# A change to a kernel

A Trainium2 kernel in Tile. Each change is traced through the code before it is run; then its result is given, and at the end why.

## The inputs

From the reference program:

~~~python
D_MODEL = 1024
BATCH = 1
SEQ = 512
DEPTH = 2
CTX_LEN = 256
GRID_W = 64
A_WIDTH = 512
A_GROUPS = 4
CHUNK = 128
B_HEADS = 8
B_QK_DIM = 64
B_V_DIM = 2 * B_QK_DIM
B_WIDTH = B_HEADS * B_V_DIM
QK_COLS = 2 * B_HEADS * B_QK_DIM
Q_BLOCK = 128
ROPE_THETA = 10000.0
C_WIDTH = 512
CONV_W = 3
N_BRANCH = 3
D_FF = 2816
EPS = 1e-6
A_U = 0
A_V = A_U + A_WIDTH
B_Q = A_V + A_WIDTH
B_K = B_Q + QK_COLS
B_V = B_K + QK_COLS
C_IN = B_V + B_WIDTH
GATE = C_IN + 3 * C_WIDTH
IN_COLS = GATE + N_BRANCH * D_MODEL
kernel_name = 'hybrid_sgu_diffattn_shortconv_dit'
_drawn_inputs = setup_inputs
def setup_inputs(seed: int = 0) -> dict:
    key = jax.random.key(seed)
    ks = jax.random.split(key, 32)
    D = D_MODEL
    def nrm(k, shape, scale):
        return jax.random.normal(k, shape, jnp.float32) * scale
    return {
        'x': nrm(ks[0], (BATCH, SEQ, D), 1.0),
        'c': nrm(ks[1], (BATCH, D), 1.0),
        'ctx': nrm(ks[2], (BATCH, CTX_LEN, D), 1.0),
        'c_ctx': nrm(ks[3], (D,), 1.0),
        'ada_w': nrm(ks[4], (DEPTH, D, 6 * D), 0.5 * D ** -0.5),
        'ada_b': nrm(ks[5], (DEPTH, 6 * D), 0.02),
        'norm1_g': 1.0 + nrm(ks[6], (DEPTH, D), 0.02),
        'norm2_g': 1.0 + nrm(ks[7], (DEPTH, D), 0.02),
        'w_in': nrm(ks[8], (DEPTH, D, IN_COLS), D ** -0.5),
        'sgu_ln_g': 1.0 + nrm(ks[9], (DEPTH, A_WIDTH), 0.02),
        'sgu_w': nrm(ks[10], (DEPTH, A_GROUPS, CHUNK, CHUNK), CHUNK ** -0.5),
        'sgu_b': 1.0 + nrm(ks[11], (DEPTH, A_GROUPS, CHUNK), 0.02),
        'q_norm_g': 1.0 + nrm(ks[12], (DEPTH, B_QK_DIM), 0.02),
        'k_norm_g': 1.0 + nrm(ks[13], (DEPTH, B_QK_DIM), 0.02),
        'lam_q1': nrm(ks[14], (DEPTH, B_QK_DIM), 0.1),
        'lam_k1': nrm(ks[15], (DEPTH, B_QK_DIM), 0.1),
        'lam_q2': nrm(ks[16], (DEPTH, B_QK_DIM), 0.1),
        'lam_k2': nrm(ks[17], (DEPTH, B_QK_DIM), 0.1),
        'subln_g': 1.0 + nrm(ks[18], (DEPTH, B_V_DIM), 0.02),
        'conv_w': nrm(ks[19], (DEPTH, CONV_W, C_WIDTH), CONV_W ** -0.5),
        'w_br_a': nrm(ks[20], (DEPTH, A_WIDTH, D), A_WIDTH ** -0.5),
        'w_br_b': nrm(ks[21], (DEPTH, B_WIDTH, D), B_WIDTH ** -0.5),
        'w_br_c': nrm(ks[22], (DEPTH, C_WIDTH, D), C_WIDTH ** -0.5),
        'w_out': nrm(ks[23], (DEPTH, D, D), D ** -0.5),
        'ffn_up': nrm(ks[24], (DEPTH, D, 2 * D_FF), D ** -0.5),
        'ffn_conv_w': nrm(ks[25], (DEPTH, CONV_W, 2 * D_FF), CONV_W ** -0.5),
        'ffn_conv_b': nrm(ks[26], (DEPTH, 2 * D_FF), 0.02),
        'ffn_down': nrm(ks[27], (DEPTH, D_FF, D), D_FF ** -0.5),
    }
def setup_inputs(seed=0):
    import zlib
    import numpy as np
    out = dict(_drawn_inputs(seed))
    spreads = {}
    factors = {'norm1_g': 4.613,
     'norm2_g': 17.838,
     'sgu_ln_g': 50.845,
     'sgu_b': 50.054,
     'q_norm_g': 32.15,
     'k_norm_g': 27.687,
     'lam_q1': 3.558,
     'lam_k1': 11.266,
     'lam_q2': 3.613,
     'lam_k2': 4.852,
     'subln_g': 200.0,
     'ffn_conv_b': 21.031}
    for name, (base, spread) in spreads.items():
        noise = np.random.default_rng([zlib.crc32(name.encode()), seed]).standard_normal(out[name].shape)
        drawn = base * np.exp(spread * noise) if base else spread * noise
        out[name] = __import__('jax').numpy.asarray(drawn.astype(out[name].dtype))
    for name, factor in factors.items():
        out[name] = (out[name] * factor).astype(out[name].dtype)
    return out
~~~

## The kernel

This version passes the check below. Parts that the changes do not touch are left out, as marked.

~~~python
import math
from contextlib import ExitStack
from itertools import islice
import numpy as np
import concourse.bass as bass
import concourse.tile as tile
from concourse import mybir
from concourse.masks import make_identity
F32 = mybir.dt.float32
F32R = mybir.dt.float32r
I32 = mybir.dt.int32
AF = mybir.ActivationFunctionType
ALU = mybir.AluOpType
AX = mybir.AxisListType
PSUM = bass.MemoryType.PSUM
DRAM = bass.MemoryType.DRAM
NL, NC, T, D = 512, 256, 768, 1024
NH, QD, VD = 8, 64, 128
FF = 2816
NFT = FF // 128
EPS = 1e-6
GROUPS = [(0, 8), (8, 16), (16, 22)]
C_U, C_VS, C_Q, C_K, C_V, C_C, C_G = 0, 512, 1024, 2048, 3072, 4096, 5632
PC_ADAB, PC_N1, PC_N2, PC_CW, PC_FW, PC_FB, PC_SUB, PC_LNG = 0, 48, 56, 64, 76, 208, 252, 253
# ... lines 25 to 33 stand in the diff
        act.sort(key=lambda e: e[1] / e[2])
        e = act[0]
        try:
            e[1] += next(e[0])
        except StopIteration:
            act.remove(e)
class Stream:
    def __init__(self, nc, dram, pool, rbufs, sbufs):
        self.nc, self.dram, self.pool = nc, dram, pool
        self.rbufs, self.sbufs = rbufs, sbufs
        self.lo_eng = nc.vector
        self.keys, self.loaded, self.split = [], 0, 0
        self.raw, self.hl = {}, {}
    def load_to(self, n):
        n = min(n, N_HALF)
        while self.loaded < n:
            i = self.loaded
            t = self.pool.tile([128, 1024], F32, tag="wraw", bufs=self.rbufs, name="wraw")
            self.nc.sync.dma_start(t, self.dram[i])
            self.raw[i] = t
            self.loaded += 1
    def split_to(self, n):
        n = min(n, N_HALF)
        while self.split < n:
            i = self.split
            self.load_to(i + 1)
            raw = self.raw.pop(i)
            hi = self.pool.tile([128, 1024], F32R, tag="whi", bufs=self.sbufs, name="whi")
            lo = self.pool.tile([128, 1024], F32R, tag="wlo", bufs=self.sbufs, name="wlo")
            self.nc.scalar.copy(hi, raw)
# ... lines 64 to 74 stand in the diff
        self.split_to(i)
        self.load_to(i + self.rbufs)
class Raw:
    def __init__(self, nc, dram, pool, bufs):
        self.nc, self.dram, self.pool, self.bufs, self.limit = nc, dram, pool, bufs, 0
        self.keys, self.loaded, self.raw = [], 0, {}
    def load_to(self, n):
        while self.loaded < min(n, self.limit):
            i = self.loaded
            t = self.pool.tile([128, 512], F32, tag="araw", bufs=self.bufs, name="araw")
            self.eng.dma_start(t, self.dram[i])
            self.raw[i] = t
            self.loaded += 1
    def start(self, pool, chunks, bufs, eng):
        self.eng = eng
        self.pool, self.bufs = pool, bufs
        self.limit = len(self.keys) + 8 * chunks
        self.load_to(len(self.keys) + min(bufs, 2))
    def take(self, *key):
        i = len(self.keys)
        self.keys.append(key)
        self.load_to(i + 1)
        return self.raw.pop(i)
# ... lines 98 to 104 stand in the diff
        t = pool.tile([128, n], F32, tag=tag + "t", bufs=1, name="rst")
        nv = pool.tile([128, n], F32, tag=tag + "n", bufs=1, name="rsn")
        self.rsqrt_in(y, v, t, nv)
        return y
    def rsqrt_in(self, y, v, t, nv):
        nc = self.nc
        nc.vector.tensor_scalar(y.bitcast(I32), v.bitcast(I32), 1, None, ALU.logical_shift_right)
        nc.vector.tensor_scalar(y.bitcast(I32), y.bitcast(I32), -1, 0x5F3759DF, ALU.mult, ALU.add)
        nc.vector.tensor_scalar(nv, v, -0.5, None, ALU.mult)
        for _ in range(3):
# ... lines 115 to 120 left out
    def gemm(self, w, ks, xs, segs, pss, c0=0, first=True, last=True):
        nc = self.nc
        hi, lo = w
        n = len(ks)
        for i, k in enumerate(ks):
            hh = hi[:, (c0 + k) * 128:(c0 + k + 1) * 128]
            hl = lo[:, (c0 + k) * 128:(c0 + k + 1) * 128]
            xh, xl = xs[k]
            st, sp = first and i == 0, last and i == n - 1
            for (o, m, _), ps in zip(segs, pss):
                nc.tensor.matmul(ps[:, :m], lhsT=hh, rhs=xh[:, o:o + m], start=st, stop=False)
                nc.tensor.matmul(ps[:, :m], lhsT=hh, rhs=xl[:, o:o + m], start=False, stop=False)
# ... lines 133 to 138 stand in the diff
        self.gemm(w, ks or list(range(8)), xs or self.h, segs, pss, c0)
        if ahead:
            self.ws.ahead()
            self.flush()
        return pss
    def flush(self):
# ... lines 145 to 197 stand in the diff
        b0 = 24 * which
        res = []
        for s in range(2):
            a = self.small.tile([128, 8], F32, tag=f"A{s}", bufs=2, name="acol")
# ... lines 202 to 269 stand in the diff
        nc.gpsimd.dma_start(rl[:, 0:RW_N], self.d["rows"][l:l + 1, :].to_broadcast([128, RW_N]))
        cs = self.slots.tile([128, T], F32, tag="A6", name="cs")[:, 0:512].rearrange("p (i b c) -> p i b c", i=2, b=4)
        nc.gpsimd.dma_start(cs, self.d["rope"])
        return rl, cs
    def attn_setup(self, l, pool, rl, cs):
        nc = self.nc
# ... lines 276 to 297 left out
    def qk_proj(self, l, h, pool, st):
# ... lines 299 to 308 left out
        for b in range(6 if l == 0 else 4):
            ps = self.mm.tile([128, 512], F32, tag="mm", name="mm")
            for k in range(8):
                hi, lo = (wa, wb)[k // 4]
                c = (k % 4) * 256
                hh, hl = self.h[k]
# ... lines 315 to 327 left out
            ps = self.mm.tile([128, 512], F32, tag="mm", name="mm")
# ... lines 329 to 341 left out
            pt = self.mm.tile([128, 512], F32, tag="mm", name="mmT")
# ... lines 343 to 379 left out
        ks = pool.tile([128, 4, 128], F32R, tag="ks", bufs=2, name="ks")
# ... lines 381 to 383 left out
    def qk_tr(self, l, h, pool, st):
# ... lines 385 to 389 left out
        for c in range(3):
            qs, ks = st.pop(("rope", c))
            t0 = c * 256
            for v in range(3):
                if v < 2 and c == 2 and l == 1:
                    continue
                pt = self.mm.tile([128, 512], F32R, tag="mm", name="mmT")
# ... lines 397 to 414 left out
        for o, m, _ in ((0, 512, 0), (512, 256, 1)):
            ps = self.mm.tile([128, 512], F32, tag="mm", name="mm")
# ... lines 417 to 425 left out
    def v_tr(self, l, h, pool, st):
# ... lines 427 to 431 left out
        for b0, nb in ((0, 4), (4, 2)):
            pt = self.mm.tile([128, 512], F32, tag="mm", name="mmT")
            for b in range(nb):
                nc.tensor.transpose(pt[:, b * 128:(b + 1) * 128], zv[:, (b0 + b) * 128:(b0 + b + 1) * 128], self.ident)
            pv = pt[:, :nb * 128].rearrange("p (b e) -> p b e", b=nb)
            nc.scalar.copy(vh[:, b0:b0 + nb, :], pv)
            nc.vector.tensor_tensor(vl[:, b0:b0 + nb, :], pv, vh[:, b0:b0 + nb, :].bitcast(F32), ALU.subtract)
            yield 430
    def c_fill(self, l, pool, scr):
        nc = self.nc
        segs = self.segs
# ... lines 443 to 448 stand in the diff
                for q in range(4):
                    self.gemm(w, [2 * q, 2 * q + 1], self.h, ((o, m, 0),), (ps,), first=(q == 0), last=(q == 3))
                    if q == 3:
                        if o == segs[-1][0]:
                            self.ws.ahead()
                        evac(o, m, ps)
                    yield 2.6 * m
        def mul(dst):
# ... lines 457 to 468 stand in the diff
        nc = self.nc
        mn = self.small.tile([128, 2], F32, tag="mn", bufs=2, name="mn")
        sm = self.small.tile([128, 2], F32, tag="sm", bufs=2, name="sm")
        p, ss = [], []
        for a in range(2):
            if a == 0 or nk > 512:
                s = self.sp.tile([128, 1024], F32, tag="S", name="S")
# ... lines 476 to 484 left out
        for a in range(2):
            if nk > 256:
                nc.vector.tensor_reduce(mn[:, a:a + 1], ss[a], AX.X, ALU.min)
            if self.np % 3 < 2:
                pa = self.slots.tile([128, T], F32, tag=f"B{3 + 2 * (self.np % 3) + a}", name="pa")
            else:
                pa = pool.tile([128, T], F32, tag=f"p{a}", bufs=1, name="pa")
# ... lines 492 to 505 left out
    def to_at(self, st, a, nk, j, pool):
# ... lines 507 to 510 left out
        for b0 in range(0, nk // 128, 4):
            nb = min(4, nk // 128 - b0)
            pt = self.mm.tile([128, 512], F32, tag="mm", name="mmT")
            for b in range(nb):
                nc.tensor.transpose(pt[:, b * 128:(b + 1) * 128], a[:, (b0 + b) * 128:(b0 + b + 1) * 128], self.ident)
            pv = pt[:, :nb * 128].rearrange("p (b e) -> p b e", b=nb)
# ... lines 517 to 520 left out
    def av(self, st, kt0, nkt, yb, t0):
        nc = self.nc
        po = self.mm.tile([128, 512], F32, tag="mm", name="mmT")
# ... lines 524 to 529 left out
    def attn(self, l, h, pool, st):
        yb = self.slots.tile([128, T], F32, tag=f"A{h}", name="yb")
        self.yb[h] = yb
        seq = [(0, 0, T), (128, 0, T), (256, 0, T), (384, 0, T)]
        if l == 0:
            seq += [(512, 512, NC), (640, 512, NC)]
        n = len(seq)
        sc, am = {}, {}
        for i in range(n + 4):
            if i >= 4 and (i - 4) % 2:
                tt, kk, nn = seq[i - 4]
                self.av(st, kk // 128, nn // 128, yb, tt - 128)
                yield 1000
            if 0 <= i - 3 < n:
                self.to_at(st, am.pop(i - 3), seq[i - 3][2], (i - 3) % 2, pool)
                yield 700
            if i < n:
                sc[i] = self.scores(pool, st, *seq[i])
            if 0 <= i - 1 < n:
                am[i - 1] = self.combine(*sc.pop(i - 1))
            yield 1300
    def subln(self, l, pool):
        nc = self.nc
        segs = self.segs
        nb = sum(s[1] for s in segs) // 128
# ... lines 555 to 560 left out
            q = self.slots.tile([128, T], F32, tag=("B6", "B7")[h % 2], name="ssq")
# ... lines 562 to 569 left out
        pss = [self.ad.tile([128, 512], F32, tag="ad", name="ssum") for _ in segs]
# ... lines 571 to 578 left out
        v, y, t, nv = [pool.tile([128, T], F32, tag="yk", name="srs") for _ in range(4)]
        for (o, m, _), ps in zip(segs, pss):
# ... lines 581 to 589 left out
                ps = self.mm.tile([128, 512], F32, tag="mm", name="mm")
# ... lines 591 to 595 left out
    def conv(self, dst, src, w, bias, segs, srcs=None):
        nc = self.nc
        for i, (o, m, _) in enumerate(segs):
            s = src[:, o:o + m] if srcs is None else srcs[i][:, :m]
            if bias is None:
                nc.scalar.activation(dst[:, o:o + m], s, AF.Identity, scale=w[1])
            else:
                nc.scalar.activation(dst[:, o:o + m], s, AF.Identity, scale=w[1], bias=bias)
            nc.vector.scalar_tensor_tensor(dst[:, o + 1:o + m], s[:, :m - 1], w[0], dst[:, o + 1:o + m],
                                           ALU.mult, ALU.add)
            nc.vector.scalar_tensor_tensor(dst[:, o:o + m - 1], s[:, 1:], w[2], dst[:, o:o + m - 1],
                                           ALU.mult, ALU.add)
# ... lines 608 to 625 left out
        segs = self.segs
        n = sum(s[1] for s in segs)
        nb = n // 128
        pc = self.pc[l]
# ... lines 630 to 654 left out
            pt = self.mm.tile([128, 512], F32, tag="mm", name="mm")
# ... lines 656 to 669 left out
            mx = self.slots.tile([128, T], F32, tag=("B6", "B7")[g % 2], name="mx")
            lng = pc[:, PC_LNG + g:PC_LNG + g + 1]
            for o, m, _ in segs:
                ps = self.mm.tile([128, 512], F32, tag="mm", name="mm")
# ... lines 674 to 691 left out
        for _ in lc:
# ... lines 693 to 698 left out
        for (o, m, _), ps in zip(self.segs, pg):
            nc.scalar.activation(s[:, o:o + m], ps[:, :m], AF.Sigmoid)
        return s
    def merge_ac(self, l, pool):
        nc = self.nc
        segs = self.segs
        n = sum(s[1] for s in segs)
        self.mp = []
        for j in range(8):
# ... lines 708 to 710 left out
            pa = self.fm(None, ks=[0, 1, 2, 3], xs=self.ya, w=w, c0=0)
# ... lines 712 to 716 left out
            sc = self.gate(l, 2, j, pool)
# ... lines 718 to 722 left out
    def merge_b(self, l, pool):
        nc = self.nc
        segs = self.segs
# ... lines 726 to 733 left out
        for j in range(8):
            sb = self.gate(l, 1, j, pool)
            yield 7800
            pb = self.fm(("wb", l, j), xs=ybs)
            for (o, m, _), ps in zip(segs, pb):
                nc.vector.tensor_tensor(sb[:, o:o + m], sb[:, o:o + m], ps[:, :m], ALU.mult)
            nc.gpsimd.tensor_tensor(sb[:, :n], sb[:, :n], self.mp[j][:, :n], ALU.add)
            mh = self.slots.tile([128, T], F32R, tag=f"A{j}", name="mh")
            ml = self.slots.tile([128, T], F32R, tag=f"B{j}", name="ml")
            self.split(mh[:, :n], ml[:, :n], sb[:, :n])
            self.m.append((mh, ml))
            yield 7800
    def residual(self, x, pss, g, j, segs):
# ... lines 747 to 760 stand in the diff
        pc = self.pc[l]
        for gi, (j0, j1) in enumerate(GROUPS):
            act = []
            for j in range(j0, j1):
                cs = []
                for v in range(2):
                    pu = self.fm(("up", l, v, j))
                    c = pool.tile([128, T], F32, tag=f"c{v}", bufs=2, name="cv")
                    f = NFT * v + j
                    self.conv(c, None, [pc[:, PC_FW + 44 * q + f:PC_FW + 44 * q + f + 1] for q in range(3)],
                              pc[:, PC_FB + f:PC_FB + f + 1], segs, pu)
                    cs.append(c)
                    if v == 0:
                        self.later.append(lambda c=c: nc.scalar.activation(c[:, :n], c[:, :n], AF.Silu))
                        yield 7800
                def glu(cs=cs, i=j - j0):
                    nc.gpsimd.tensor_tensor(cs[1][:, :n], cs[1][:, :n], cs[0][:, :n], ALU.mult)
                    ah = self.slots.tile([128, T], F32R, tag=f"A{i}", name="ah")
                    al = self.slots.tile([128, T], F32R, tag=f"B{i}", name="al")
                    self.split(ah[:, :n], al[:, :n], cs[1][:, :n])
                    act.append((ah, al))
                if j < j1 - 1:
                    self.later.append(glu)
# ... lines 784 to 795 stand in the diff
        def psum_all():
            es = ExitStack()
            self.ad = es.enter_context(tc.tile_pool(name="ad", bufs=2, space=PSUM))
            self.mm = es.enter_context(tc.tile_pool(name="mm", bufs=6, space=PSUM))
            return es
        def run(g):
            for _ in g:
                pass
        with tc.tile_pool(name="const", bufs=1) as const, tc.tile_pool(name="w", bufs=1) as wp, \
                tc.tile_pool(name="slots", bufs=1) as slots, tc.tile_pool(name="scr", bufs=1, space=DRAM) as scr:
            self.slots, self.small = slots, const
            cc = const.tile([128, 8, 2], F32, name="cc")
            nc.scalar.dma_start(cc, d["cc"])
            self.silu = const.tile([128, 8, 2], F32, name="silu")
# ... lines 810 to 820 stand in the diff
            nc.scalar.copy(self.identr, self.ident)
            self.ones = const.tile([128, 128], F32, name="ones")
            nc.vector.memset(self.ones, 1.0)
            self.pc, self.mod = [], []
            for l in range(2):
                t = const.tile([128, PC_N], F32, name=f"pc{l}")
                nc.scalar.dma_start(t, d["pcol"][l])
                self.pc.append(t)
                self.mod.append([const.tile([128, 48], F32, name=f"mod{l}{s}") for s in range(2)])
            xscr = scr.tile([8, 128, NL], F32, name="xscr")
            cscr = self.cscr = scr.tile([4, 128, T], F32, name="cscr")
            self.yb = [None] * 8
            xpool = tc.tile_pool(name="x0", bufs=1)
            xp = xpool.__enter__()
            xt = []
            mmp = psum_all()
            def load_x():
                t = xp.tile([128, T], F32, tag=f"x{len(xt)}", name="x")
                nc.sync.dma_start(t, d["xT"][len(xt)])
                xt.append(t)
            self.ast.start(xp, 4, 14, nc.sync)
# ... lines 842 to 879 stand in the diff
                            if g is None:
                                return
                            yield from g
                            count -= 1
                    chalf = 7800 if l == 0 else 5200
                    def project(h):
                        yield from self.qk_proj(l, h, ap, st[h])
                        vp = self.v_proj(l, h, ap, st[h])
                        yield next(vp)
                        self.qk_norm(l, h, ap, st[h])
                        yield next(vp)
                        yield next(vp)
                        st[h]["rope", 0] = self.qk_rope(l, 0, ap, st[h])
                        yield from vp
# ... lines 894 to 909 stand in the diff
                self.subg = const.tile([128, 1], F32, tag="subg", bufs=1, name="subg")
                nc.vector.tensor_scalar(self.subg, self.pc[l][:, PC_SUB:PC_SUB + 1], 1.0 - lam_init, None, ALU.mult)
                with tc.tile_pool(name="yk", bufs=16) as yk:
                    class PP:
                        def __init__(self, tmp):
                            self.tmp = tmp
                        def tile(self, shape, dt, tag=None, bufs=None, name=None):
                            if tag == "yk":
                                return yk.tile(shape, dt, tag=tag, name=name)
                            return self.tmp.tile(shape, dt, tag=tag, bufs=bufs or 1, name=name)
                    with tc.tile_pool(name="tmpa", bufs=1) as tmp:
                        pp = PP(tmp)
                        weave((self.branch_a(l, pp), 62000), (self.subln(l, pp), 17000))
                    with tc.tile_pool(name="tmpb", bufs=1) as tmp:
                        pp = PP(tmp)
# ... lines 925 to 931 stand in the diff
                n = sum(s[1] for s in self.segs)
                for k in range(8):
# ... lines 934 to 950 stand in the diff
def build(nc, shapes):
    d = {n: nc.dram_tensor(n, s, F32, kind="ExternalInput").ap() for n, s in shapes.items()}
    out = nc.dram_tensor("outT", (8, 128, NL), F32, kind="ExternalOutput").ap()
    with tile.TileContext(nc) as tc:
        net = Net(tc, d, out)
        with tc.manual_schedule():
            net.run()
    return net
SHAPES = {
    "w": (N_HALF, 128, 1024), "ada": (N_ADA, 128, 512), "cc": (128, 8, 2), "xT": (8, 128, T),
# ... lines 961 to 964 left out
def rope_tables():
# ... lines 966 to 968 left out
    ang = (pos[:, :, None] * inv).reshape(NL, 32).astype(np.float64)
# ... lines 970 to 973 left out
    return np.ascontiguousarray(t.transpose(2, 0, 1, 3))
def ktile(a):
    k, n = a.shape[0] // 128, a.shape[1]
    return a.reshape(k, 128, n).transpose(1, 0, 2).reshape(128, k * n)
def half_of(key, x):
# ... lines 979 to 986 stand in the diff
        return ktile(w[part * 512:(part + 1) * 512][:, cols])
    if kind == "v":
        return ktile(w[:, C_V + key[2] * 128:C_V + (key[2] + 1) * 128])
    if kind == "c":
        c0 = C_C + key[2] * 512 + key[3] * 128
        return ktile(w[:, c0:c0 + 128])
    if kind == "vs":
        c0 = C_VS + key[2] * 128
        return ktile(w[:, c0:c0 + 128])
# ... lines 996 to 1008 left out
        return ktile(x["w_out"][l][:, key[2] * 128:(key[2] + 1) * 128])
# ... lines 1010 to 1013 left out
    j0, j1 = GROUPS[key[2]]
    return ktile(x["ffn_down"][l][j0 * 128:j1 * 128, key[3] * 128:(key[3] + 1) * 128])
def cols(a):
    return a.reshape(-1, 128).T
def layout(x, net):
# ... lines 1019 to 1021 left out
    for i, key in enumerate(net.ws.keys):
# ... lines 1023 to 1025 left out
    ad = np.zeros(SHAPES["ada"], f)
    for i, (l, n, q) in enumerate(net.ast.keys):
        ad[i] = x["ada_w"][l][q * 128:(q + 1) * 128, n * 512:(n + 1) * 512]
# ... lines 1029 to 1053 left out
~~~

## The check

Each version is built for the chip and then run in the instruction-level simulator with its race detector on. The run must end, and the outputs must be finite and agree with the reference within bounds. A version can fail by a data race, a semaphore race, a deadlock, NaN or inf, wrong values, a read of memory that it has not written, or a refusal by the build. The simulator fills memory that was never written with NaN and refuses most reads of bytes that still belong to an earlier tile. Tile gives a tile its slot at its first write; tiles of one tag take their slots in the order in which the code first writes them, while other ready work may be reordered; a deadlock over slots is found when the kernel is built.

## Change 1, to the kernel above

~~~diff
--- before.py
+++ after.py
@@ -25,9 +25,8 @@
 PC_N = 257
 RW_QG, RW_KG, RW_QS, RW_KS, RW_LAM, RW_N = 0, 64, 128, 192, 256, 512
 N_HALF = 2 * (NH * 3 + 12 + 4 + 4 + 24 + 8 + 8 + 8 + 44 + 24)
-N_FULL = 11
-N_HALF += 4 * (24 - N_FULL)
-N_ADA = 8 * N_FULL
+N_ADA = 8 * 24
+N_LAST = 3
 def weave(*gens):
     act = [[g, 0.0, float(tot)] for g, tot in gens]
     while act:
@@ -64,11 +63,11 @@
             self.lo_eng.tensor_tensor(lo, raw, hi.bitcast(F32), ALU.subtract)
             self.hl[i] = (hi, lo)
             self.split += 1
-    def take(self, *key):
+    def take(self, *key, ahead=1):
         i = len(self.keys)
         self.keys.append(key)
-        self.split_to(i + 2)
-        self.load_to(i + 2 + self.rbufs)
+        self.split_to(i + 1 + ahead)
+        self.load_to(i + 1 + ahead + self.rbufs)
         return self.hl.pop(i)
     def ahead(self):
         i = len(self.keys) + 2
@@ -98,7 +97,7 @@
 class Net:
     def __init__(self, tc, d, out):
         self.tc, self.nc, self.d, self.out = tc, tc.nc, d, out
-        self.later = []
+        self.later, self.pre = [], {}
         self.np = 0
     def rsqrt(self, pool, v, n, tag):
         y = pool.tile([128, n], F32, tag=tag + "y", bufs=1, name="rsy")
@@ -133,6 +132,9 @@
             for (o, m, _), ps in zip(segs, pss):
                 nc.tensor.matmul(ps[:, :m], lhsT=hl, rhs=xh[:, o:o + m], start=False, stop=sp)
     def fm(self, key, ks=None, xs=None, segs=None, w=None, c0=0, ahead=True):
+        if key in self.pre:
+            self.flush()
+            return self.pre.pop(key)
         segs = segs or self.segs
         w = w or self.ws.take(*key)
         pss = [self.mm.tile([128, 512], F32, tag="mm", name="mm") for _ in segs]
@@ -145,53 +147,65 @@
         todo, self.later = self.later, []
         for f in todo:
             f()
-    def ada_fin(self, rows, l, n, nr):
-        nc = self.nc
-        pt = self.ad.tile([128, 512], F32, tag="ad", name="ad")
-        for i in range(4):
-            nc.tensor.transpose(pt[:, nr * i:nr * i + nr], rows[0:nr, i * 128:(i + 1) * 128], self.ident[0:nr, 0:nr])
-        pv = pt[:, 0:4 * nr].rearrange("p (i s) -> p s i", s=nr)
-        for s in range(2):
-            m = self.mod[l][s][:, 4 * n:4 * n + 4]
-            nc.vector.tensor_tensor(m, pv[:, s, :], self.pc[l][:, PC_ADAB + 4 * n:PC_ADAB + 4 * n + 4], ALU.add)
-            if nr == 4:
-                nc.vector.tensor_tensor(m, pv[:, s + 2, :], m, ALU.add)
-    def ada_full(self, l, n):
+    def ada_fin(self, cols, l, n):
+        for s, c in enumerate(cols):
+            self.nc.vector.tensor_tensor(self.mod[l][s][:, 4 * n:4 * n + 4], c,
+                                         self.pc[l][:, PC_ADAB + 4 * n:PC_ADAB + 4 * n + 4], ALU.add)
+    def ada_pe(self, l, n):
         nc = self.nc
         ps = self.ad.tile([128, 512], F32, tag="ad", name="ad")
         for q in range(8):
             raw = self.ast.take(l, n, q)
             nc.tensor.matmul(ps[0:2, :], lhsT=self.silu[:, q, :], rhs=raw, start=(q == 0), stop=(q == 7))
             self.ast.load_to(len(self.ast.keys) + self.ast.bufs)
-            yield (ps, 2) if q == 7 else None
-    def ada_split(self, l, n):
-        nc = self.nc
-        ps = self.ad.tile([128, 512], F32, tag="ad", name="ad")
-        for q in range(4):
-            hi, lo = self.ws.take("ada", l, n, q)
-            for kk in range(2):
-                k = 2 * q + kk
-                for i, w in enumerate((hi, lo)):
-                    nc.tensor.matmul(ps, lhsT=self.silur[:, 4 * k:4 * k + 128], rhs=w[:, kk * 512:(kk + 1) * 512],
-                                     start=(k == 0 and i == 0), stop=(k == 7 and i == 1))
-            self.ws.ahead()
-            yield (ps, 4) if q == 3 else None
+            if q < 7:
+                yield 1000
+        rows = self.small.tile([2, 512], F32, tag="adarow", bufs=1, name="adarow")
+        nc.scalar.copy(rows, ps[0:2, :])
+        yield 1000
+        def fin():
+            pt = self.ad.tile([128, 512], F32, tag="ad", name="ad")
+            for i in range(4):
+                nc.tensor.transpose(pt[:, 2 * i:2 * i + 2], rows[:, i * 128:(i + 1) * 128], self.ident[0:2, 0:2])
+            pv = pt[:, 0:8].rearrange("p (i s) -> p s i", s=2)
+            self.ada_fin([pv[:, s, :] for s in range(2)], l, n)
+        yield fin
+    def ada_dve(self, l, n):
+        nc = self.nc
+        ns = 2 if l == 0 or n < 4 else 1
+        acc = [self.ast.pool.tile([128, 512], F32, tag=f"aacc{s}", bufs=2, name="aacc") for s in range(ns)]
+        for q in range(8):
+            raw = self.ast.take(l, n, q)
+            for s in range(ns):
+                sc = self.silu[:, q, s:s + 1]
+                if q == 0:
+                    nc.vector.tensor_scalar(acc[s], raw, sc, None, ALU.mult)
+                else:
+                    nc.vector.scalar_tensor_tensor(acc[s], raw, sc, acc[s], ALU.mult, ALU.add)
+            self.ast.load_to(len(self.ast.keys) + self.ast.bufs)
+            yield 500 * ns
+        def fin():
+            pt = self.ad.tile([128, 512], F32, tag="ad", name="ad")
+            for s in range(ns):
+                for i in range(4):
+                    nc.tensor.matmul(pt[:, 4 * s + i:4 * s + i + 1], lhsT=acc[s][:, i * 128:(i + 1) * 128],
+                                     rhs=self.ones[:, 0:1], start=True, stop=True)
+            self.ada_fin([pt[:, 4 * s:4 * s + 4] for s in range(ns)], l, n)
+        yield fin
     def ada_chunks(self, f, lst):
         pend = None
         for l, n in lst:
             for i, r in enumerate(f(l, n)):
                 if pend and i == 1:
-                    self.ada_fin(*pend)
+                    pend()
                     pend = None
-                if r:
-                    ps, nr = r
-                    rows = self.small.tile([4, 512], F32, tag="adarow", bufs=1, name="adarow")
-                    self.nc.scalar.copy(rows[0:nr, :], ps[0:nr, :])
-                    pend = (rows, l, n, nr)
-                yield 1000
+                if callable(r):
+                    pend = r
+                else:
+                    yield r
         if pend:
-            self.ada_fin(*pend)
-        yield 1000
+            pend()
+        yield 500
     def scales(self, l, which):
         nc = self.nc
         g = self.pc[l][:, (PC_N1, PC_N2)[which]:(PC_N1, PC_N2)[which] + 8]
@@ -202,68 +216,111 @@
             nc.vector.scalar_tensor_tensor(a, self.mod[l][s][:, b0 + 8:b0 + 16], 1.0, g, ALU.add, ALU.mult)
             res.append((a, self.mod[l][s][:, b0:b0 + 8]))
         return res
-    def sq_acc(self, pool, k, x, n, eng=None):
+    def sq_acc(self, pool, k, x, o, m):
         nc = self.nc
         if k == 0:
-            self.acc = pool.tile([128, T], F32, tag="nacc", bufs=1, name="nacc")
-            nc.scalar.activation(self.acc[:, :n], x[:, :n], AF.Square)
+            if o == 0:
+                self.acc = pool.tile([128, T], F32, tag="nacc", bufs=1, name="nacc")
+            nc.scalar.activation(self.acc[:, o:o + m], x[:, o:o + m], AF.Square)
         else:
             s = pool.tile([128, T], F32, tag="nsq", bufs=2, name="nsq")
-            nc.scalar.activation(s[:, :n], x[:, :n], AF.Square)
-            (eng or nc.vector).tensor_tensor(self.acc[:, :n], self.acc[:, :n], s[:, :n], ALU.add)
-    def norm_stat(self, segs):
-        nc = self.nc
-        nb = sum(s[1] for s in segs) // 128
-        n = nb * 128
-        v = self.small.tile([128, 6], F32, tag="nv", bufs=1, name="nv")
-        for b0 in range(0, nb, 4):
-            b1 = min(nb, b0 + 4)
-            ps = self.mm.tile([128, 512], F32, tag="mm", name="mm")
-            for b in range(b0, b1):
-                nc.tensor.matmul(ps[:, (b - b0) * 128:(b - b0 + 1) * 128], lhsT=self.acc[:, b * 128:(b + 1) * 128],
-                                 rhs=self.ones, start=True, stop=True)
-            nc.vector.tensor_scalar(v[:, b0:b1], ps.rearrange("p (b c) -> p b c", c=128)[:, 0:b1 - b0, 0],
-                                    1.0 / D, EPS, ALU.mult, ALU.add)
-        yield 2000
-        r = self.rsqrt(self.small, v[:, 0:nb], nb, f"n{nb}")
-        rp = []
-        for b0 in range(0, nb, 4):
-            b1 = min(nb, b0 + 4)
-            ps = self.mm.tile([128, 512], F32, tag="mm", name="mm")
-            for b in range(b0, b1):
-                nc.tensor.matmul(ps[:, (b - b0) * 128:(b - b0 + 1) * 128], lhsT=r[:, b:b + 1].to_broadcast([128, 128]),
-                                 rhs=self.ident, start=True, stop=True)
-            rp.append(ps)
-        self.rp = rp
-    def norm_all(self, pool, l, which, xt, segs):
-        yield 4000
-        yield from self.norm_stat(segs)
-        yield from self.norm_apply(pool, l, which, xt, segs)
-    def norm_apply(self, pool, l, which, xt, segs):
-        nc = self.nc
-        sc = self.scales(l, which)
+            nc.scalar.activation(s[:, o:o + m], x[:, o:o + m], AF.Square)
+            nc.vector.tensor_tensor(self.acc[:, o:o + m], self.acc[:, o:o + m], s[:, o:o + m], ALU.add)
+    def norm_stat(self, o, m):
+        nc = self.nc
+        nb = m // 128
+        ps = self.mm.tile([128, 512], F32, tag="mm", name="mm")
+        for b in range(nb):
+            nc.tensor.matmul(ps[:, b * 128:(b + 1) * 128], lhsT=self.acc[:, o + b * 128:o + (b + 1) * 128],
+                             rhs=self.ones, start=True, stop=True)
+        v = self.small.tile([128, nb], F32, tag=f"nv{nb}", bufs=2, name="nv")
+        nc.vector.tensor_scalar(v, ps.rearrange("p (b c) -> p b c", c=128)[:, 0:nb, 0], 1.0 / D, EPS, ALU.mult, ALU.add)
+        return self.rsqrt(self.small, v, nb, f"n{nb}")
+    def norm_rows(self, pool, r, o, m):
+        nc = self.nc
+        if o == 0:
+            self.rb = pool.tile([128, T], F32, tag="rb", bufs=1, name="rb")
+        ps = self.mm.tile([128, 512], F32, tag="mm", name="mm")
+        for b in range(m // 128):
+            nc.tensor.matmul(ps[:, b * 128:(b + 1) * 128], lhsT=r[:, b:b + 1].to_broadcast([128, 128]),
+                             rhs=self.ident, start=True, stop=True)
+        nc.scalar.copy(self.rb[:, o:o + m], ps[:, :m])
+    def norm_h(self):
         self.h = []
-        n = sum(s[1] for s in segs)
+        for k in range(8):
+            hh = self.slots.tile([128, T], F32R, tag=f"H{2 * k}", name="hh")
+            hl = self.slots.tile([128, T], F32R, tag=f"H{2 * k + 1}", name="hl")
+            self.h.append((hh, hl))
+    def norm_apply(self, pool, sc, xt, seg):
+        nc = self.nc
+        o, m, s = seg
+        a, b = sc[s]
         def scaled(k):
-            t = pool.tile([128, T], F32, tag="nsq", bufs=2, name="nt")
-            for o, m, s in segs:
-                a, b = sc[s]
-                nc.vector.scalar_tensor_tensor(t[:, o:o + m], xt[k][:, o:o + m], a[:, k:k + 1],
-                                               self.rp[o // 512][:, :m], ALU.mult, ALU.mult)
+            t = pool.tile([128, T], F32, tag="nsq", bufs=2, name="nt")[:, :m]
+            nc.vector.scalar_tensor_tensor(t, xt[k][:, o:o + m], a[:, k:k + 1], self.rb[:, o:o + m], ALU.mult, ALU.mult)
             return t
         t = scaled(0)
         for k in range(8):
-            hh = self.slots.tile([128, T], F32R, tag=f"H{2 * k}", name="hh")
-            hl = self.slots.tile([128, T], F32R, tag=f"H{2 * k + 1}", name="hl")
-            for o, m, s in segs:
-                nc.scalar.activation(hh[:, o:o + m], t[:, o:o + m], AF.Identity, bias=sc[s][1][:, k:k + 1])
+            hh, hl = (q[:, o:o + m] for q in self.h[k])
+            nc.scalar.activation(hh, t, AF.Identity, bias=b[:, k:k + 1])
             t1 = scaled(k + 1) if k < 7 else None
-            for o, m, s in segs:
-                nc.vector.scalar_tensor_tensor(hl[:, o:o + m], t[:, o:o + m], sc[s][1][:, k:k + 1],
-                                               hh[:, o:o + m].bitcast(F32), ALU.add, ALU.subtract)
+            nc.vector.scalar_tensor_tensor(hl, t, b[:, k:k + 1], hh.bitcast(F32), ALU.add, ALU.subtract)
             t = t1
-            self.h.append((hh, hl))
-            yield 3000
+            yield
+    def parts(self):
+        return [(0, 512, 0), (512, 256, 1)] if len(self.segs) == 2 else [(0, 256, 0), (256, 256, 0)]
+    def place(self, pss, o, m):
+        return pss[1] if len(pss) == 2 and o else pss[0][:, o:o + m]
+    def norm_pre(self, pool, l, which, xt, parts, keys, segs, ra=None):
+        pa, pb = parts
+        if ra is None:
+            ra = self.norm_stat(*pa[:2])
+        sc = self.scales(l, which)
+        self.norm_rows(pool, ra, *pa[:2])
+        self.norm_h()
+        ws, pss = [], []
+        ga = self.norm_apply(pool, sc, xt, pa)
+        use_b = pb[0] in [s[0] for s in segs] or segs[0][1] > pb[0]
+        next(ga)
+        rb = None
+        for k in range(8):
+            for i, key in enumerate(keys):
+                if k == 0:
+                    ws.append(self.ws.take(*key, ahead=0))
+                    pss.append([self.mm.tile([128, 512], F32, tag="mm", name="mm") for _ in segs])
+                self.gemm(ws[i], [k], self.h, [pa], [self.place(pss[i], *pa[:2])], first=(k == 0), last=(k == 7))
+            if k < 7:
+                next(ga)
+            if k == 2:
+                rb = self.norm_stat(*pb[:2])
+            if k == 4:
+                self.norm_rows(pool, rb, *pb[:2])
+        gb = self.norm_apply(pool, sc, xt, pb)
+        for k in range(8):
+            next(gb)
+            if use_b:
+                for i in range(len(keys)):
+                    self.gemm(ws[i], [k], self.h, [pb], [self.place(pss[i], *pb[:2])], first=(k == 0), last=(k == 7))
+        for key, p in zip(keys, pss):
+            self.pre[key] = p
+        self.ws.ahead()
+    def tail(self, pool, keys, ks, xs, resid, parts):
+        pa, pb = parts
+        ws = [self.ws.take(*key, ahead=0 if i else len(keys) - 1) for i, key in enumerate(keys)]
+        m0 = 8 - len(keys)
+        for i, w in enumerate(ws):
+            ps = self.mm.tile([128, 512], F32, tag="mm", name="mm")
+            self.gemm(w, ks, xs, [pa], [ps])
+            resid(m0 + i, pa, ps)
+        r = None
+        for i, w in enumerate(ws):
+            ps = self.mm.tile([128, 512], F32, tag="mm", name="mm")
+            self.gemm(w, ks, xs, [pb], [ps])
+            self.ws.split_to(len(self.ws.keys) + i + 1)
+            if i == 0:
+                r = self.norm_stat(*pa[:2])
+            resid(m0 + i, pb, ps)
+        return r
     def attn_load(self, l):
         nc = self.nc
         rl = self.slots.tile([128, T], F32, tag="A7", name="rl")
@@ -443,6 +500,11 @@
         n = sum(s[1] for s in segs)
         pc = self.pc[l]
         def half(b, i, evac):
+            pss = self.pre.pop(("c", l, b, i), None)
+            if pss:
+                for (o, m, _), ps in zip(segs, pss):
+                    evac(o, m, ps)
+                return
             w = self.ws.take("c", l, b, i)
             for o, m, _ in segs:
                 ps = self.mm.tile([128, 512], F32, tag="mm", name="mm")
@@ -457,12 +519,21 @@
             def f(o, m, ps):
                 nc.vector.tensor_tensor(dst[:, o:o + m], dst[:, o:o + m], ps[:, :m], ALU.mult)
             return f
+        ps = {}
+        def first(i):
+            ps[i] = self.slots.tile([128, T], F32, tag=("B7", "B6")[i == 1], name="cp")
+            return half(1, i, lambda o, m, q: nc.scalar.copy(ps[i][:, o:o + m], q[:, :m]))
+        for g in (first(0), half(2, 0, mul(ps[0])), first(1)):
+            for _ in g:
+                pass
+        yield
         for i in range(4):
-            p = self.slots.tile([128, T], F32, tag="B7", name="cp")
-            yield half(1, i, lambda o, m, ps: nc.scalar.copy(p[:, o:o + m], ps[:, :m]))
-            yield half(2, i, mul(p))
-            c = pool.tile([128, T], F32, tag="cc", bufs=1, name="cc")
-            self.conv(c, p, [pc[:, PC_CW + 4 * j + i:PC_CW + 4 * j + i + 1] for j in range(3)], None, segs)
+            if i > 1:
+                yield first(i)
+            if i:
+                yield half(2, i, mul(ps[i]))
+            c = pool().tile([128, T], F32, tag="cc", bufs=1, name="cc")
+            self.conv(c, ps[i], [pc[:, PC_CW + 4 * j + i:PC_CW + 4 * j + i + 1] for j in range(3)], None, segs)
             yield half(0, i, mul(c))
             nc.sync.dma_start(scr[i][:, :n], c[:, :n])
     def scores(self, pool, st, t0, k0, nk):
@@ -747,14 +818,16 @@
         for (o, m, s), ps in zip(segs, pss):
             self.nc.vector.scalar_tensor_tensor(x[:, o:o + m], ps[:, :m], self.mod[self.l][s][:, g + j:g + j + 1],
                                                 x[:, o:o + m], ALU.mult, ALU.add)
-    def w_out(self, l, pool, tmp, xt):
-        n = sum(s[1] for s in self.segs)
-        for j in range(8):
+    def w_out(self, l, pool, xt):
+        def resid(j, p, ps):
+            self.residual(xt[j], [ps], 16, j, [p])
+            self.sq_acc(pool, j, xt[j], *p[:2])
+        for j in range(8 - N_LAST):
             po = self.fm(("wo", l, j), xs=self.m)
-            self.residual(xt[j], po, 16, j, self.segs)
-            self.sq_acc(tmp, j, xt[j], n)
-            yield 7800
-    def ffn(self, l, pool, xt, after):
+            for s, ps in zip(self.segs, po):
+                resid(j, s, ps)
+        return self.tail(pool, [("wo", l, j) for j in range(8 - N_LAST, 8)], list(range(8)), self.m, resid, self.parts())
+    def ffn(self, l, pool, xt, xp, after):
         nc = self.nc
         segs = self.segs
         n = sum(s[1] for s in segs)
@@ -784,12 +857,20 @@
                 else:
                     glu()
                 yield 7800
-            for mt in range(8):
-                pd = self.fm(("dn", l, gi, mt), ks=list(range(j1 - j0)), xs=act)
-                self.residual(xt[mt], pd, 40, mt, segs)
-                if gi == 2:
-                    after(mt)
+            ks = list(range(j1 - j0))
+            cut = gi == 2 and l == 0
+            for mt in range(8 - N_LAST if cut else 8):
+                pd = self.fm(("dn", l, gi, mt), ks=ks, xs=act)
+                for s, ps in zip(segs, pd):
+                    self.residual(xt[mt], [ps], 40, mt, [s])
+                    if gi == 2:
+                        after(mt, s)
                 yield 7800
+            if cut:
+                def resid(mt, p, ps):
+                    self.residual(xt[mt], [ps], 40, mt, [p])
+                    after(mt, p)
+                self.tail_r = self.tail(xp, [("dn", l, gi, mt) for mt in range(8 - N_LAST, 8)], ks, act, resid, self.parts())
     def run(self):
         tc, nc, d = self.tc, self.nc, self.d
         S_FULL, S_LAT = ((0, 512, 0), (512, 256, 1)), ((0, 512, 0),)
@@ -810,11 +891,6 @@
             nc.scalar.activation(self.silu, cc, AF.Silu)
             self.ws = Stream(nc, d["w"], wp, 2, 3)
             self.ast = Raw(nc, d["ada"], None, 0)
-            self.silur = const.tile([128, 160], F32R, name="silur")
-            sv = self.silur[:, 0:32].rearrange("p (k s) -> p k s", s=4)
-            nc.vector.memset(self.silur.bitcast(F32), 0.0)
-            nc.scalar.copy(sv[:, :, 0:2], self.silu)
-            nc.vector.tensor_tensor(sv[:, :, 2:4], self.silu, sv[:, :, 0:2].bitcast(F32), ALU.subtract)
             self.ident = const.tile([128, 128], F32, name="ident")
             make_identity(nc, self.ident)
             self.identr = const.tile([128, 128], F32R, name="identr")
@@ -842,38 +918,36 @@
             for k in range(4):
                 self.ast.load_to(3 * k + 3)
                 load_x()
-            ada0 = self.ada_chunks(self.ada_full, [(0, n) for n in range(4)])
+            ada0 = self.ada_chunks(self.ada_pe, [(0, n) for n in range(4)])
             for k in range(8):
                 for _ in range(3):
                     next(ada0)
                 if len(xt) < 8:
                     load_x()
-                self.sq_acc(xp, k, xt[k], T)
+                for o, m, _ in S_FULL:
+                    self.sq_acc(xp, k, xt[k], o, m)
             self.ws.load_to(2)
-            st0 = self.norm_stat(S_FULL)
-            weave((islice(ada0, 5), 5000), (st0, 3500))
+            self.segs = S_FULL
+            r = self.norm_stat(0, 512)
             self.ws.split_to(2)
             run(ada0)
-            run(self.norm_apply(xp, 0, 0, xt, S_FULL))
-            ada_m = {0: [(0, n) for n in (4, 5, 6, 7, 8, 9, 10, 11)], 1: [(1, 9)]}
-            ada_f = {0: [(1, 0), (1, 1), (1, 2), (1, 3)], 1: []}
-            ada_n2 = {0: [(1, n) for n in (4, 5)], 1: [(1, 10), (1, 11)]}
-            ada_n1 = {0: [], 1: [(1, 6), (1, 7), (1, 8)]}
+            ada_m = {0: [(0, n) for n in range(4, 12)], 1: [(1, n) for n in range(4, 12)]}
+            ada_f = {0: [(1, n) for n in range(4)], 1: []}
             for l in range(2):
                 self.l = l
-                self.segs = S_FULL
                 tabs = self.attn_load(l)
-                if l:
-                    weave((self.norm_all(xp, l, 0, xt, S_FULL), 30000),
-                          (self.ada_chunks(self.ada_full, ada_n1[l]), 8000 * len(ada_n1[l]) + 1000))
+                segs = S_LAT if l else S_FULL
+                self.norm_pre(xp, l, 0, xt, self.parts(), [("c", l, b, i) for b, i in ((1, 0), (2, 0), (1, 1))], segs, r)
+                self.segs = segs
+                ap = None
+                cgen = self.c_fill(l, lambda: ap, cscr)
+                next(cgen)
                 mmp.close()
                 xpool.__exit__(None, None, None)
-                self.segs = S_FULL if l == 0 else S_LAT
                 with tc.tile_pool(name="attn", bufs=1) as ap, tc.tile_pool(name="pmm", bufs=4, space=PSUM) as self.mm, \
                         tc.tile_pool(name="ps", bufs=2, space=PSUM) as self.sp:
                     self.ws.lo_eng = nc.gpsimd
                     st = [dict() for _ in range(8)]
-                    cgen = self.c_fill(l, ap, cscr)
                     def fill(count):
                         while count:
                             g = next(cgen, None)
@@ -894,16 +968,15 @@
                     def turn(h, count):
                         weave((self.qk_tr(l, h, ap, st[h]), 6800), (fill(count), count * chalf))
                         run(self.v_tr(l, h, ap, st[h]))
-                    run(fill(1))
                     self.attn_setup(l, ap, *tabs)
                     run(project(0))
-                    turn(0, 2)
+                    turn(0, 1)
                     for h in range(8):
                         if h < 7:
                             weave((self.attn(l, h, ap, st[h]), 20200 if l == 0 else 15200), (project(h + 1), 23500))
                             turn(h + 1, 1)
                         else:
-                            weave((self.attn(l, h, ap, st[h]), 20200 if l == 0 else 15200), (fill(99), 2 * chalf))
+                            weave((self.attn(l, h, ap, st[h]), 20200 if l == 0 else 15200), (fill(99), chalf))
                 self.ws.lo_eng = nc.vector
                 mmp = psum_all()
                 lam_init = 0.8 - 0.6 * math.exp(-0.3 * l)
@@ -925,7 +998,8 @@
                         def merge():
                             yield from self.merge_ac(l, pp)
                             yield from self.merge_b(l, pp)
-                        weave((merge(), 312000), (self.ada_chunks(self.ada_split, ada_m[l]), 4000 * len(ada_m[l]) + 1000))
+                        self.ast.start(tmp, len(ada_m[l]), 3, nc.gpsimd)
+                        weave((merge(), 312000), (self.ada_chunks(self.ada_dve, ada_m[l]), 8000 * len(ada_m[l]) + 1000))
                 xpool = tc.tile_pool(name=f"x{l + 1}", bufs=1)
                 xp = xpool.__enter__()
                 xt = []
@@ -934,17 +1008,20 @@
                     t = xp.tile([128, T], F32, tag=f"x{k}", name="x")
                     nc.gpsimd.dma_start(t[:, :n], d["xT"][k] if l == 0 else xscr[k])
                     xt.append(t)
-                self.ast.start(xp, len(ada_n2[l]) + (len(ada_n1[1]) if l == 0 else 0), 4, nc.gpsimd)
-                run(self.w_out(l, xp, xp, xt))
-                weave((self.norm_all(xp, l, 1, xt, self.segs), 30000), (self.ada_chunks(self.ada_full, ada_n2[l]), 8000 * len(ada_n2[l]) + 1000))
+                r = self.w_out(l, xp, xt)
+                self.norm_pre(xp, l, 1, xt, self.parts(), [("up", l, 0, 0), ("up", l, 1, 0), ("up", l, 0, 1)], self.segs, r)
                 with tc.tile_pool(name="ff", bufs=1) as fp:
-                    def after(mt):
+                    def after(mt, s):
+                        if s[0] == 0 and l == 0:
+                            nc.sync.dma_start(xscr[mt], xt[mt][:, :NL])
                         if l == 0:
-                            nc.sync.dma_start(xscr[mt], xt[mt][:, :NL])
-                            self.sq_acc(xp, mt, xt[mt], T)
+                            self.sq_acc(xp, mt, xt[mt], *s[:2])
                         else:
                             nc.sync.dma_start(self.out[mt], xt[mt][:, :NL])
-                    weave((self.ffn(l, fp, xt, after), 530000), (self.ada_chunks(self.ada_split, ada_f[l]), 4000 * len(ada_f[l]) + 1000))
+                    self.ast.start(fp, len(ada_f[l]), 3, nc.gpsimd)
+                    weave((self.ffn(l, fp, xt, xp, after), 530000),
+                          (self.ada_chunks(self.ada_dve, ada_f[l]), 8000 * len(ada_f[l]) + 1000))
+                r = getattr(self, "tail_r", None)
             mmp.close()
             xpool.__exit__(None, None, None)
         assert len(self.ws.keys) == N_HALF and len(self.ast.keys) == N_ADA, (len(self.ws.keys), len(self.ast.keys))
@@ -979,8 +1056,6 @@
     kind, l = key[0], key[1]
     w = x["w_in"][l]
     dp = d_perm()
-    if kind == "ada":
-        return ktile(x["ada_w"][l][key[3] * 256:(key[3] + 1) * 256, key[2] * 512:(key[2] + 1) * 512])
     if kind == "qk":
         h, part = key[2], key[3]
         cols = np.concatenate([b + a * 512 + h * 64 + dp for b in (C_Q, C_K) for a in range(2)])
~~~

### Trace

**Step 1. The hunks, in order.**
- Constants: N_ADA = 192, N_LAST = 3; `N_HALF` loses its ada halves.
- `Stream.take` gains `ahead`.
- `Net.pre` and `fm` hand over PSUM tiles computed early.
- `ada_full`/`ada_split` become `ada_pe`/`ada_dve`, using tags `aacc{s}`, `adarow`, `ad`. `ada_dve` makes `ns` columns.
- `sq_acc`, `norm_stat`, `norm_rows`, `norm_apply` work per part, using tags `nacc`, `nsq`, `nv4`/`nv2`, `rb`, `mm`, `H0..H15`.
- `norm_pre` and `tail` run GEMMs of three weights part by part.
- `c_fill` takes its early halves from `pre`; its staging tiles use `B7` and, for i == 1, `B6`. `pool` becomes a callable.
- `w_out`, `ffn`, `after`: per segment, with `tail` at the end.
- `run`: no `silur`, new ada lists, `norm_pre` before the attention pools, one fewer fill before head 0.
- `half_of` drops the "ada" kind.

**Step 2. Weight stream, `whi`/`wlo` with 3 slots.** Does holding three weights block the stream? In `tail` the first `take` has ahead = 2, so with stream index i it runs `split_to(i + 3)`. Half i+2 needs the slot of half i-1, whose GEMM has already been issued. The next two takes split nothing new. In the second loop `self.ws.split_to(len(self.ws.keys) + i + 1)` stands after weight i's last GEMM, so each new split reuses a finished slot. `norm_pre` then takes three already split halves with `ahead=0` and calls `ahead()` only after the last GEMM. At the start `split_to(2)` is followed by takes that reach 3. The stream holds at most three, with two raws waiting.

**Step 3. PSUM, `mm` with 6 banks.** `norm_pre` creates six tiles for two segments. A bank is taken at the first write, so the three part-a tiles take banks at k = 0, while the part-b tiles wait for the second loop. At k = 2 and k = 4 `norm_stat` and `norm_rows` need one bank each beside three. Part b brings the held total to six with no temporary left. In layer 1 `place` returns `pss[0][:, 0:512]`, and `use_b` is false because 512 is neither in [0] nor below 512. For the latent parts (0,256) and (256,256) one bank carries two groups, one after the other: the first ends at k = 7 before the second's `start`. The second clears only written bits, so the first group's finished data stays, as the Trainium skill's PSUM page states. This fits.

**Step 4. Consumption of `pre`.** The FFN asks for ("up", l, 0, 0), ("up", l, 1, 0), ("up", l, 0, 1) in that order, the order of the keys. For c, `next(cgen)` runs `first(0)`, `half(2, 0, ...)`, `first(1)`, which pop all three keys before `mmp.close()`. The tuple is built left to right, so `ps[0]` exists when `mul(ps[0])` is evaluated. The bare `yield` is taken by this `next`, so `fill` never sees its None. `pool()` is first called after `ap` is bound.

**Step 5. How long does `ps[1]` in `B6` live?** `first(1)` writes it before attention: `tag=("B7", "B6")[i == 1]`. Its later uses are `half(2, 1, mul(ps[1]))` and the conv at i = 1. The generator by hand:
- `turn(0, 1)`: `fill(1)` resumes at i = 0, runs conv on `ps[0]`, yields `half(0, 0)`; the count reaches zero.
- `weave(attn(0), project(1))`: no fill in it.
- `turn(1, 1)`: resumes, stores c, goes to i = 1 and yields `half(2, 1)`.
- `turn(2, 1)`: conv of `ps[1]`, then `half(0, 1)`.

So `ps[1]` is live through all of `attn(0)` and `attn(1)`, and its last reader is traced in `turn(2, 1)`.

**Step 6. Does attention use `B6`?** `scores` allocates `tag=f"B{3 + 2 * (self.np % 3) + a}"` when `self.np % 3 < 2`. For np % 3 = 0 the tags are B3 and B4; for 1 they are B5 and, at a = 1, B6; for 2 they come from `pool`. `np` starts at 0, its increment is in an unprinted line, and `attn(0)` in layer 0 calls `scores` six times. With one increment per call, the second call wants B6. The old staging tile used only B7, outside 3..6, so this overlap is new.

**Step 7. Could the wait for B6 be satisfied?** `slots` has `bufs=1`. The `pa` tile cannot be first written until `ps[1]` is released, and the release depends on all its accessors, including the multiply of `half(2, 1)`. That multiply reads an `mm` tile filled by a later GEMM. Could that GEMM be moved ahead? Its tile has tag "mm" of the four-bank pool `pmm`, and tiles of one tag get slots in code order. Before it stand the `to_at` transposes and the `av` output of `attn(0)`, also tag "mm". Those transposes need the result of `combine`, which works on the `scores` output including this `pa`. The cycle is: `pa` (B6) waits for `ps[1]`'s release; that waits for `half(2, 1)`; its `mm` slot waits for `attn(0)`'s `mm` tiles; they wait for `pa`. Reordering ready work does not open it.

**Step 8. Would B7 alone have the same trouble?** `ps[0]` in B7 is read by the conv in `turn(0, 1)` and attention never asks for B7. `ps[2]` follows in B7 after that. Only B6 is affected.

**Step 9. Modulation columns.** `ns = 2 if l == 0 or n < 4 else 1`, so for l = 1, n = 4..11 only `mod[1][0]` is written. `scales(1, 1)` still runs `for s in range(2)` and reads `self.mod[l][s][:, b0 + 8:b0 + 16]`, columns 32..39 of `mod[1][1]`. No printed line writes those. The resulting `a` for s = 1 is unused, since the latent parts have s = 0, but the read itself takes unwritten bytes. This second fault would appear late in the simulation.

**Step 10. Ada operands.** `ada_dve` finishes with `lhsT=acc[s][:, i*128:(i+1)*128]`, `rhs=self.ones[:, 0:1]`, a [128, 1] fp32 output in PSUM: legal. Up to eight single-column groups share a bank, each started and stopped by itself, so cleared bits harm nothing. The counts are 4+8 chunks for layer 0 and 4+8 for layer 1, 24 × 8 = 192 = N_ADA.

**Step 11. Weighing.** The slot cycle on B6 belongs to slot assignment, so it is met when the kernel is built, before any simulated instruction. It rests on an unseen detail, the increment of `np`, which the three-way rotation makes all but sure. The unwritten read of `mod[1][1]` would come only afterwards. The forecast is a deadlock over slots found by the build.

Verdict before the run: it deadlocks (chance of passing: 4 in 100).

### Result

The version deadlocked.

~~~text
DeadlockException: Deadlock detected!
Tile pa_1159 (needed by I-1160, InstActivation from kernel.py::563) is waiting for a slot of tag 'B6' of pool 'slots' (bufs=1); all of that tag's slots are held by cp_623.
Tile S_1187 (needed by I-1188, InstMatmult from kernel.py::551) is waiting for a slot of tag 'S' (without tag= or offset=, a tile's tag is its name) of pool 'ps' (bufs=2); all of that tag's slots are held by S_1150, S_1182.
Tile wraw_1468 (needed by I-1469, InstDMACopy from kernel.py::51) is waiting for a slot of tag 'wraw' (without tag= or offset=, a tile's tag is its name) of pool 'w' (bufs=2); all of that tag's slots are held by wraw_1073, wraw_1113.
If the tiles on a line above must be live at the same time, raise bufs= for their tag or give some of them another tag.
  line 1125, in kernel: net = build(nc, SHAPES)
  line 1031, in build: with tile.TileContext(nc) as tc:
~~~

## Trying a fix

Steps 5 to 7 found this fault: `cp_623` is `ps[1]`, the holder of `B6` (bufs=1), and `pa_1159` is the waiting `pa` of step 6. The `S` and `wraw` lines follow from that stall. Step 9's unwritten `mod[1][1]` read is mended too.

~~~diff
--- before.py
+++ after.py
@@ -212,5 +212,5 @@
         b0 = 24 * which
         res = []
-        for s in range(2):
+        for s in range(len(self.segs)):
             a = self.small.tile([128, 8], F32, tag=f"A{s}", bufs=2, name="acol")
             nc.vector.scalar_tensor_tensor(a, self.mod[l][s][:, b0 + 8:b0 + 16], 1.0, g, ALU.add, ALU.mult)
@@ -971,5 +971,5 @@
                     self.attn_setup(l, ap, *tabs)
                     run(project(0))
-                    turn(0, 1)
+                    turn(0, 3)
                     for h in range(8):
                         if h < 7:
~~~

Three fills in `turn(0, 3)` trace `half(0, 0)`, `half(2, 1)`, then the conv of `ps[1]` and `half(0, 1)`, so B6 is released independently of `attn(0)`. Six of the nine halves remain for seven turns, and `fill` ends cleanly when none is left. `scales(1, 1)` now sees one segment and skips unwritten columns, while `scales(1, 0)` still sees two. The main risk is a fault in later phases or left-out lines that the deadlock hid. Chance of passing: 76 in 100.

The patched version passed the check.

The run confirms that the patched version builds and passes; it was not run on a chip. The patch cures the slot cycle by consuming `ps[1]` before `attn(0)`. It gives up an overlap: `turn(7, 1)` finds no c half left, and neither does the weave of `attn(7)`. Another staging tag that stays free until the conv of `ps[1]` in `turn(2, 1)` should also do. The `scales` hunk was never run alone. That the `S` and `wraw` waits follow from the stall is likely, not shown.

## Why change 1 failed

The deciding rule is this: a tag's slots are handed out in the order of first writes, and a slot stays held until its tile's last accessor. With `bufs=1`, a tile that is live through a phase must therefore share no tag with that phase's tiles, unless its last readers can finish without them. Before the change every staging tile sat in `B7`, which the `pa` tiles never take. That the `mm` order closes the cycle is likely, since the message names no `mm` tile.

On a chip. The build stops while the instructions are being ordered, so no program exists and nothing reaches a chip.

The trace in hindsight. The forecast was right. Steps 5 to 7 decided it.

Step 1 is false where it says "one fewer fill before head 0". The old code ran `run(fill(1))` and `turn(0, 2)`, three fills; the new code runs `turn(0, 1)`, one fill, so there are two fewer.

Step 6 rested on the unprinted increment of `np`; the wait of the `pa` tile bears it out.

Step 9's second fault, the read of unwritten `mod[1][1]` columns 32 to 39, was not seen in a run, because the build stopped first. The patched version does not have it: `range(len(self.segs))` gives one pass for l = 1 and which = 1.

To carry over. When a change writes a tile earlier and lets it live across a later phase, list every tag that phase computes, f-string tags with their modulo cases included, and check that none with `bufs=1` is the same tag before the tile's last reader, unless that reader can finish without the phase's tiles.
